# A change to a kernel

A Trainium2 kernel in raw Bass. Each change is traced through the code before it is run; then its result is given, and at the end why.

## The inputs

From the reference program:

~~~python
D_MODEL = 1024
BATCH = 1
SEQ = 1024
DEPTH = 1
DEC_BATCH = 1
DEC_SEQ = 64
PAST_LEN = 128
CHUNK = 64
HEAD_DIM = 64
MIX_WIDTH = D_MODEL
W_A = MIX_WIDTH // 2
W_B = MIX_WIDTH - W_A
H_A = W_A // HEAD_DIM
H_B = W_B // HEAD_DIM
N_PREV_CHUNKS = 8
BAND_CHUNKS = N_PREV_CHUNKS + 1
BAND_PAST = N_PREV_CHUNKS * CHUNK
REL_CLIP = 128
N_REL = 2 * REL_CLIP + 1
Q_BLOCK = 128
N_GROUPS = 4
EXPERTS_PER_GROUP = 8
N_EXPERTS = N_GROUPS * EXPERTS_PER_GROUP
TOP_K_IN_GROUP = 2
D_EXPERT = D_MODEL // 4
IN_COLS = 3 * W_A + H_A + 3 * W_B
SPLITS = (W_A, 2 * W_A, 3 * W_A, 3 * W_A + H_A, 3 * W_A + H_A + W_B, 3 * W_A + H_A + 2 * W_B)
N_MOD = 6
RMS_EPS = 1e-6
ATTN_SCALE = HEAD_DIM ** -0.5
FORGET_BIAS_INIT = 3.0
kernel_name = 'hymba_fox_chunkband_hmoe_stream_step'
~~~

The reference program's inputs, by name, type and shape:

~~~text
x_prompt: float32 [1, 1024, 1024]
x_sample: float32 [1, 64, 1024]
cache_k_a: float32 [1, 1, 128, 8, 64]
cache_v_a: float32 [1, 1, 128, 8, 64]
cache_logf_a: float32 [1, 1, 128, 8]
cache_k_b: float32 [1, 1, 128, 8, 64]
cache_v_b: float32 [1, 1, 128, 8, 64]
c_prompt: float32 [1, 1024]
c_sample: float32 [1, 1024]
w_ada: float32 [1, 1024, 6144]
b_ada: float32 [1, 6144]
norm_mix: float32 [1, 1024]
norm_ffn: float32 [1, 1024]
w_in: float32 [1, 1024, 3080]
b_fgate: float32 [1, 8]
rel_bias: float32 [1, 8, 257]
onorm_a: float32 [1, 512]
onorm_b: float32 [1, 512]
w_out: float32 [1, 1024, 1024]
w_router_group: float32 [1, 1024, 4]
b_router_group: float32 [1, 4]
w_router_expert: float32 [1, 1024, 32]
b_router_expert: float32 [1, 32]
w_gate: float32 [1, 32, 1024, 256]
w_up: float32 [1, 32, 1024, 256]
w_down: float32 [1, 32, 256, 1024]
norm_final: float32 [1024]
~~~

## The kernel

This version passes the check below. Parts that the changes do not touch are left out, as marked.

~~~python
from contextlib import ExitStack
import concourse.bass as bass
from concourse import mybir
F32 = mybir.dt.float32
F32R = mybir.dt.float32r
I32 = mybir.dt.int32
ALU = mybir.AluOpType
ACT = mybir.ActivationFunctionType
AX = mybir.AxisListType
P = 128
D = 1024
NC = D // P
SEQ, DEC, PAST = 1024, 64, 128
NT = SEQ // P
TOK = SEQ + DEC
HD = 64
# ... lines 17 to 19 left out
BAND_TILES = 5
BAND = BAND_TILES * P
NG, EPG, NE = 4, 8, 32
NR = NG + NE
DE = 256
# ... lines 25 to 37 stand in the diff
FAR = 1 << 20
BIG = 1e38
V_C, V_BADA, V_NMIX, V_ONORM, V_NFFN, V_END = 0, 16, 64, 72, 80, 88
K_ID, K_ONES = 0, P
K_PRIG = 2 * P
K_PRIE = K_PRIG + NG
# ... lines 44 to 50 stand in the diff
HALVES = 12
GROUP = 32
HELD = 4
# ... lines 54 to 57 left out
def alone(eng, sem, value, waited):
    eng.wait_ge(sem, value)
    eng.sem_inc(waited, 1)
def ahead(i, j, m):
    return (j + m) % 2, i + (j + m) // 2
def rep(ap, dim, n):
    a = ap.unsqueeze(dim)
    shape = list(a.shape)
    shape[dim] = n
    return a.to_broadcast(shape)
class Scope:
    def __init__(self, nc, ctx, name):
        self.nc, self.ctx, self.name = nc, ctx, name
        self.sems = []
    def sb(self, name, shape, dt=F32):
        return self.ctx.enter_context(self.nc.sbuf_tensor(f"{self.name}_{name}_sb", shape, dt))
    def ps(self, name, shape, dt=F32):
        return self.ctx.enter_context(self.nc.psum_tensor(f"{self.name}_{name}_ps", shape, dt))
    def sem(self, name):
        self.sems.append(self.ctx.enter_context(self.nc.semaphore(f"{self.name}_{name}_sem")))
        return self.sems[-1]
class Own:
    def __init__(self, eng, sem, base=0):
        self.eng, self.sem, self.base, self.n = eng, sem, base, 0
    def __call__(self, ins, wait=True):
        ins.then_inc(self.sem, 1)
        self.n += 1
        if wait:
            self.eng.wait_ge(self.sem, self.base + self.n)
def build(nc, a, o):
    with ExitStack() as ctx:
        keep = Scope(nc, ctx, "keep")
        consts = keep.sb("consts", [P, K_END])
        vecs = keep.sb("vecs", [P, V_END])
        mod = keep.sb("mod", [P, 6, NC, 2])
        rows_all = keep.sb("rows_all", [P, NT + 1, D])
        waited = keep.sem("waited")
        k = dict(
            waited=waited,
            consts=consts, vecs=vecs, mod=mod, rows_all=rows_all,
            forget=nc.dram_tensor("forget_bias", (8, KEYS), F32, kind="Internal").ap(),
            h2=nc.dram_tensor("h2_rows", (TOK, D), F32, kind="Internal").ap(),
            lists=nc.dram_tensor("lists", (LISTS, 4), I32, kind="Internal").ap(),
            yrows=nc.dram_tensor("expert_rows", (2 * TOK, D), F32, kind="Internal").ap(),
        )
        with ExitStack() as attention:
            hT = [attention.enter_context(nc.sbuf_tensor(f"hT_{n}", [P, NC, TOK], F32R)) for n in ("hi", "lo")]
            with ExitStack() as c:
                s = Scope(nc, c, "in")
                modulate_in(nc, s, a, o, k, hT)
                k["past"] = s.sems
            w_scope = Scope(nc, attention, "w_qkv")
            w = dict(raw=w_scope.sb("raw", [P, NC // 2, 3 * P]), hi=w_scope.sb("hi", [P, NC, 3 * P], F32R),
                     lo=w_scope.sb("lo", [P, NC, 3 * P], F32R))
            k["w_ld"], k["w_split"] = w_scope.sem("ld"), w_scope.sem("split")
            for group in ("fox", "band"):
                with ExitStack() as c:
# ... lines 115 to 121 stand in the diff
                experts(nc, Scope(nc, c2, "moe"), a, k)
            with ExitStack() as c2:
                finish(nc, Scope(nc, c2, "fin"), a, o, k, g2)
def modulation_rows(pe, w, sc, out):
    parts = P // GROUP
    for kc in range(NC):
        first = GROUP * (kc % parts)
        ins = pe.matmul(out[first:first + GROUP, :], sc[:, kc, :], w[:, kc, :], start=(kc < parts), stop=(kc >= NC - parts))
    return ins
def modulate_in(nc, s, a, o, k, hT):
    consts, vecs, mod = k["consts"], k["vecs"], k["mod"]
# ... lines 133 to 141 left out
    half = s.sb("minus_half", [P, 1])
# ... lines 143 to 153 left out
    xT_ps = [s.ps(f"xT{j}", [P, NC, P]) for j in range(2)]
    mod_ps = s.ps("mod", [P, 512])
# ... lines 156 to 164 left out
    xT_ready, xT_out_act, xT_out_dve = s.sem("xT_ready"), s.sem("xT_out_act"), s.sem("xT_out_dve")
# ... lines 166 to 169 left out
    own_dve, own_act = s.sem("own_dve"), s.sem("own_act")
# ... lines 171 to 195 left out
    def _(pool):
# ... lines 197 to 204 left out
        def lower(t, j):
            r = rows_of(t)
            pool.wait_ge(hi_done, t + 1)
            cols = bass.ds(t * P, r)
# ... lines 209 to 215 left out
    def _(act):
# ... lines 217 to 220 left out
        def load(t, j):
# ... lines 222 to 226 left out
        own = Own(act, own_act)
# ... lines 228 to 265 left out
    def _(pe):
        pe.wait_ge(silu_done, 1)
        ident = consts[:, K_ID:K_ID + P]
# ... lines 269 to 319 left out
    def _(dve):
        own = Own(dve, own_dve)
# ... lines 322 to 363 left out
        one = consts[0:8, K_ONES:K_ONES + 1]
# ... lines 365 to 371 left out
def unit_keys(group, t):
    if t == NT:
        return [(SEQ, PAST, "cache"), (SEQ + PAST, DEC, NT)]
    first = max(0, t - BAND_TILES + 1) if group == "band" else 0
    return [(b * P, P, b) for b in range(first, t + 1)]
def attend(nc, s, group, a, o, k, hT, w):
    fox = group == "fox"
    consts, rows_all, waited = k["consts"], k["rows_all"], k["waited"]
    g = 0 if fox else 1
    ident = consts[:, K_ID:K_ID + P]
# ... lines 382 to 405 left out
    slot = [t % 4 for t in range(NT)] + [1]
# ... lines 407 to 413 left out
        s.sem(n) for n in ("pT_ready", "pT_out", "o_ready", "oT_out", "back_ready", "rden_done", "o_out"))
# ... lines 415 to 492 left out
    def _(pe):
        with pe.Fori(0, PAIRS) as i:
            def rows(t):
# ... lines 496 to 498 left out
                last = max((v for v in range(t) if slot[v] == slot[t]), default=None)
# ... lines 500 to 541 left out
            def transpose(u):
                (t, h), kb = units[u], keys[u]
                r = rows_of(t)
                alone(pe, exp_done, UNITS * i + u + 1, waited)
                for b0, b1 in chunks[u]:
                    for b in range(b0, b1):
                        m = kb[b][1]
                        ins = pe.transpose(pT_ps[0:m, b, 0:r], probs[u % 2][0:r, b * P:b * P + m], ident[0:r, 0:r])
                    ins.then_inc(pT_ready, 1)
# ... lines 551 to 592 left out
    def _(dve):
# ... lines 594 to 598 left out
        with dve.Fori(0, PAIRS) as i:
# ... lines 600 to 604 left out
            def lower(t):
# ... lines 606 to 609 left out
                if t < TILES:
                    low = q_both[HD:P, :, t * P:t * P + r]
# ... lines 612 to 658 left out
    def _(act):
# ... lines 660 to 667 left out
        with act.Fori(0, PAIRS) as i:
# ... lines 669 to 675 left out
            def upper(t):
# ... lines 677 to 682 left out
                act.activation(k_hi[:, :, k0:k0 + r], bank[:, 2:4, :], ACT.Copy).then_inc(hi_done, 1)
            def exp(u):
                r, n = rows_of(units[u][0]), sum(b[1] for b in keys[u])
                act.wait_ge(max_done, UNITS * i + u + 1)
                act.activation(probs[u % 2][0:r, 0:n], probs[u % 2][0:r, 0:n], ACT.Exp, bias=nmax[0:r, u:u + 1],
                               scale=-1.0, accum_out=denom[0:r, u:u + 1]).then_inc(exp_done, 1)
            def columns_out(at):
                r = rows_of(ORDER[at])
                act.wait_ge(o_ready, TILES * i + at + 1)
                act.activation(oT[:, 0:r], o_ps[at % 2][:, 0:r], ACT.Copy).then_inc(oT_out, 1)
            def rows_out(at):
                t = ORDER[at]
                r = rows_of(t)
                act.wait_ge(back_ready, TILES * i + at + 1)
                act.wait_ge(rden_done, UNITS * i + 2 * at + 2)
                for h in range(2):
                    ins = act.activation(rows_all[0:r, t, bass.ds(i * P + (512 * g + HD * h), HD)],
                                         o_ps[at % 2][0:r, P + HD * h:P + HD * h + HD], ACT.Copy,
                                         scale=rden[0:r, 2 * at + h:2 * at + h + 1])
# ... lines 702 to 710 left out
            for u in range(UNITS):
# ... lines 712 to 715 left out
                elif u % 2 == 0 and u >= 2:
                    columns_out(u // 2 - 1)
# ... lines 718 to 724 stand in the diff
    w_out = s.sb("w_out", [P, NC, D])
    w_r = s.sb("w_r", [P, NC, NR])
    b_r = s.sb("b_r", [P, NR])
    earlier = s.sb("earlier", [P, P])
    g1, sh2, a2 = (s.sb(n, [P, 2, D]) for n in ("gate1_rows", "shift2_rows", "scale2_rows"))
    a2col = s.sb("a2col", [P, NC, 2])
    half = s.sb("minus_half", [P, 2 * NG * 2])
    x = s.sb("x", [P, D])
# ... lines 733 to 739 left out
    h2 = s.sb("h2", [P, D])
# ... lines 741 to 754 left out
    oh = s.sb("oh", [P, 2, NE])
    dv, ev, den = s.sb("dv", [P, 1]), s.sb("ev", [P, 1]), s.sb("den", [P, 1])
    picked = s.sb("picked", [P, NE])
    before = s.sb("before", [P, NE])
    slot = s.sb("slot", [P, NE])
    junk = s.sb("junk", [P, NE])
    slot_f = s.sb("slot_f", [P, 2])
# ... lines 762 to 773 stand in the diff
    ld, gate_cols, gate_ready, gate_out = s.sem("ld"), s.sem("gate_cols"), s.sem("gate_ready"), s.sem("gate_out")
    half_set, scaled, zeroed = s.sem("half_set"), s.sem("scaled"), s.sem("zeroed")
    osq_done, hms_done, hr_done, on_ready = s.sem("osq_done"), s.sem("hms_done"), s.sem("hr_done"), s.sem("on_ready")
    oT_ready, oT_out, y_ready, y_used = s.sem("oT_ready"), s.sem("oT_out"), s.sem("y_ready"), s.sem("y_used")
    x_ld, x1_done, xsq_done, ms_done, rstd_done = (s.sem(n) for n in ("x_ld", "x1_done", "xsq_done", "ms_done", "rstd_done"))
    scaled_h2, h2_ready, h2_stored = s.sem("scaled_h2"), s.sem("h2_ready"), s.sem("h2_stored")
# ... lines 780 to 786 stand in the diff
    GATES = [(G1, g1), (SH2, sh2), (SC2, a2), (G2, g2)]
    LOOP = range(0, NT - 3)
    def over_steps(eng, step):
        for n in range(-3, 0):
            step(n)
        with eng.Fori(LOOP.start, LOOP.stop) as n:
# ... lines 793 to 800 left out
    def _(sp):
        sp.dma_start(w_out[:, :, :], a["w_out"]).then_inc(ld, 16)
        sp.dma_start(w_r[:, :, :], a["w_r"]).then_inc(ld, 16)
        sp.dma_start(b_r[:, :], rep(a["b_r"], 0, P)).then_inc(ld, 16)
        sp.dma_start(earlier[:, :], a["consts"][:, K_BEFORE:K_BEFORE + P]).then_inc(ld, 16)
        def step(n):
            t = n + 1
            if live(t):
                r = rows_of(t)
                sp.wait_ge(x1_done, t)
                sp.dma_start(x[0:r, :], xs if r == DEC else xp[bass.ds(t * P, P), :]).then_inc(x_ld, 16)
            if live(n):
                r = rows_of(n)
                sp.wait_ge(h2_ready, n + 1)
                sp.dma_start(k["h2"][bass.ds(n * P, r), :], h2[0:r, :]).then_inc(h2_stored, 16)
        over_steps(sp, step)
        sp.wait_ge(h2_stored, 16 * (NT + 1))
    @block.gpsimd
    def _(pool):
# ... lines 820 to 825 stand in the diff
                t, r = n + 1, rows_of(n + 1)
                pool.wait_ge(x_ld, 16 * (t + 1))
                pool.wait_ge(y_used, t + 1)
                pool.tensor_tensor(tile_rows(t, r), y[0:r, :], x[0:r, :], ALU.add).then_inc(x1_done, 1)
            if live(n + 3):
                t, r = n + 3, rows_of(n + 3)
                pool.wait_ge(hms_done, t + 1)
                pool.tensor_tensor(hr[0:r, :], hs[0:r, :], half[0:r, :], ALU.pow).then_inc(hr_done, 1)
            if live(n + 1):
                t, r = n + 1, rows_of(n + 1)
                pool.wait_ge(ms_done, t + 1)
                pool.tensor_tensor(rstd[0:r, :], ms[0:r, :], half[0:r, 0:1], ALU.pow).then_inc(rstd_done, 1)
                pool.wait_ge(scaled_h2, t + 1)
                pool.tensor_tensor(h2[0:r, :], h2[0:r, :], sh2[0:r, cond_of(t), :], ALU.add).then_inc(h2_ready, 1)
            if live(n):
                r = rows_of(n)
                alone(pool, slots_done, n + 1, waited)
                for pick in range(2):
                    pool.indirect_dma_start(k["lists"], bass.IndirectOffsetOnAxis(ap=slot_i[0:r, pick:pick + 1], axis=0),
                                            entry[0:r, pick, :], None, bounds_check=LISTS - 1, oob_is_err=False)\
# ... lines 846 to 851 stand in the diff
        for n, (sec, _) in enumerate(GATES):
            for cond in range(2):
# ... lines 854 to 857 left out
                for c in range(NC):
                    col = a2col[:, c, cond:cond + 1] if sec == SC2 else mod[:, sec, c, cond:cond + 1]
# ... lines 860 to 885 left out
        def route(t):
# ... lines 887 to 892 left out
        def positions(t):
# ... lines 894 to 897 left out
            pe.matmul(pos_ps[0:r, 0:NE], ones[:, 0:r], before[:, :], start=False, stop=True).then_inc(pos_ready, 1)
        def step(n):
# ... lines 900 to 903 left out
            if live(n):
                route(n)
# ... lines 906 to 908 left out
                positions(n)
        over_steps(pe, step)
# ... lines 911 to 921 stand in the diff
            _, dst = GATES[m // 2]
            src = (oT_ps, h2T_ps)[m % 2]
            act.wait_ge(gate_ready, m + 1)
            act.activation(dst[:, m % 2, :], src[:, :, :].rearrange("p c n -> p (c n)"), ACT.Copy).then_inc(gate_out, 1)
        def step(n):
            if live(n):
                r = rows_of(n)
                act.wait_ge(h2T_ready, n + 1)
                act.activation(h2T[:, :, 0:r], h2T_ps[:, :, 0:r], ACT.Copy).then_inc(h2T_out, 1)
            if live(n + 2):
                r = rows_of(n + 2)
                act.wait_ge(oT_ready, n + 3)
                act.activation(oT[:, :, 0:r], oT_ps[:, :, 0:r], ACT.Copy).then_inc(oT_out, 1)
# ... lines 935 to 951 left out
    def _(dve):
# ... lines 953 to 958 left out
        dve.tensor_copy(tok[:, :, :], consts[:, K_TOK:K_TOK + 4].rearrange("p (a b) -> p a b", a=2)).then_inc(w_own, 1)
# ... lines 960 to 963 left out
        def gated(t):
# ... lines 965 to 967 left out
            dve.tensor_tensor(y[0:r, :], y_ps[0:r, :], g1[0:r, cond_of(t), :], ALU.mult).then_inc(y_used, 1)
# ... lines 969 to 994 left out
        def pick(t):
# ... lines 996 to 1007 left out
            own(dve.scalar_tensor_tensor(em[0:r, :].rearrange("p (g e) -> p g e", g=NG), rep(pen[0:r, :], 2, EPG), 1e30,
                                         lg[0:r, NG:NR].rearrange("p (g e) -> p g e", g=NG), ALU.mult, ALU.add),
                wait=False)
# ... lines 1011 to 1023 left out
            dve.wait_ge(listed, 32 * t)
# ... lines 1025 to 1054 left out
        index = consts[:, K_TOK:K_TOK + 1]
        own = Own(dve, g_own)
        dve.wait_ge(cnt_ready, 1)
        cnt = pos_ps[:, 64:64 + NE]
        one = ones[:, 0:2 * NE]
        own(dve.tensor_scalar(nb_i[:, :], cnt, float(BLOCK - 1), None, ALU.add))
        own(dve.tensor_scalar(nb_i[:, :], nb_i[:, :], 6, None, ALU.logical_shift_right))
        own(dve.tensor_copy(nb[:, 1, :], nb_i[:, :]))
# ... lines 1063 to 1154 stand in the diff
        if dn is not None:
            eng.dma_start(dn, a["w_dn"][bass.ds(ex, 1)].rearrange("a p k n -> p (a k) n")).then_inc(dn_sem, 16)
    @block.sync
# ... lines 1158 to 1235 stand in the diff
            pe.wait_ge(hidden_done, p + 1)
# ... lines 1237 to 1332 stand in the diff
    ya, yb = s.sb("ya", [P, TILES, D]), s.sb("yb", [P, TILES, D])
    squares = s.sb("squares", [P, D])
    ms, rstd = s.sb("ms", [P, TILES]), s.sb("rstd", [P, TILES])
    half = s.sb("minus_half", [P, 1])
    norm = s.sb("norm", [P, D])
# ... lines 1338 to 1341 left out
        s.sem(n) for n in ("summed", "gated", "x_done", "sq_done", "ms_done", "rstd_done", "out_ready"))
    block = s.ctx.enter_context(nc.Block())
    @block.sync
    def _(sp):
        for t in range(TILES):
            r = rows_of(t)
            sp.dma_start(ya[0:r, t, :], k["yrows"][t * P:t * P + r, :]).then_inc(y_ld[t], 16)
            sp.dma_start(yb[0:r, t, :], k["yrows"][t * P + TOK:t * P + TOK + r, :]).then_inc(y_ld[t], 16)
            if t == 0:
                sp.dma_start(norm[:, :], rep(a["norm_final"], 0, P)).then_inc(norm_ld, 16)
# ... lines 1352 to 1358 left out
    def _(pool):
        pool.memset(half[:, :], -0.5).then_inc(half_set, 1)
        pool.wait_ge(half_set, 1)
        for t in range(TILES):
            r = rows_of(t)
            pool.wait_ge(sq_done, t + 1)
            pool.tensor_scalar(ms[0:r, t:t + 1], ms[0:r, t:t + 1], 1.0 / D, EPS, ALU.mult, ALU.add).then_inc(ms_done, 1)
            pool.wait_ge(ms_done, t + 1)
            pool.tensor_tensor(rstd[0:r, t:t + 1], ms[0:r, t:t + 1], half[0:r, :], ALU.pow).then_inc(rstd_done, 1)
# ... lines 1368 to 1375 left out
    def _(dve):
        def residual(t):
# ... lines 1378 to 1384 left out
            dve.tensor_tensor(y, y, rows_all[0:r, t, :], ALU.add).then_inc(x_done, 1)
# ... lines 1386 to 1396 left out
def constants():
# ... lines 1398 to 1401 left out
    c[:, K_CAUSAL:K_CAUSAL + P] = np.where(j <= i, 0.0, NEG)
    c[:, K_BEFORE:K_BEFORE + P] = i < j
    c[:, K_ONES:K_ONES + P] = 1.0
    c[:, K_PRIG:K_PRIG + NG] = NG - np.arange(NG)
    c[:, K_PRIE:K_PRIE + NE] = NE - np.arange(NE)
# ... lines 1407 to 1412 stand in the diff
    import concourse.bacc as bacc
    from concourse.bass_utils import run_bass_kernel_spmd
# ... lines 1415 to 1424 left out
    vecs = np.concatenate([
# ... lines 1426 to 1467 left out
~~~

## The check

Each version is built for the chip and then run in the instruction-level simulator with its race detector on. The run must end, and the outputs must be finite and agree with the reference within bounds. A version can fail by a data race, a semaphore race, a deadlock, NaN or inf, wrong values, a read of memory that it has not written, or a refusal by the build. The simulator fills memory that was never written with NaN and refuses most reads of bytes that still belong to an earlier tile.

## Change 1, to the kernel above

~~~diff
--- before.py
+++ after.py
@@ -25,13 +25,14 @@
 BLOCK = 64
 NBLK = (2 * TOK + NE * (BLOCK - 1)) // BLOCK
 ROUNDS = (NBLK + 3) // 4
-QUADS = (ROUNDS + 1) // 2
 REGION = TOK
 DUMMY = NE * REGION
 LISTS = DUMMY + P
-SLOTS = 3
-T_START, T_EXPERT, T_SLOT, T_NEED, T_HELD, T_FREE, T_ROUNDS, T_LOADS = 0, 2 * P, 3 * P, 4 * P, 5 * P, 6 * P, 7 * P, 7 * P + 1
-TABLE = 7 * P + 2
+SLOTS = 2
+STEPS = 2 * ROUNDS
+LOOK = STEPS + 4
+T_FIRST, T_EXPERT, T_ROUNDS, T_SLOT, T_NEED, T_HELD, T_FREE, T_LOADS = 0, P, 2 * P, 3 * P, 4 * P, 5 * P, 6 * P, 7 * P
+EARLY, TABLE = 2 * P + 1, 7 * P + 1
 SCALE = HD ** -0.5
 EPS = 1e-6
 NEG = -1e30 / SCALE
@@ -44,7 +45,8 @@
 K_BASE = K_PRIE + NE
 K_TOK = K_BASE + NE
 K_SUM = K_TOK + 4
-K_END = K_SUM + 2
+K_FOLD = K_SUM + 2
+K_END = K_FOLD + 1
 K_CAUSAL, K_BEFORE = K_END, K_END + P
 K_ALL = K_END + 2 * P
 SH1, SC1, G1, SH2, SC2, G2 = range(6)
@@ -115,7 +117,12 @@
                     attend(nc, Scope(nc, c, group), group, a, o, k, hT, w)
         with ExitStack() as c:
             g2 = c.enter_context(nc.sbuf_tensor("gate2_rows", [P, 2, D], F32))
-            k["table"] = c.enter_context(nc.sbuf_tensor("block_table", [1, TABLE], I32))
+            route = Scope(nc, c, "route")
+            k["route"] = dict(
+                table=route.sb("table", [1, TABLE], I32), at=route.sb("at", [P, LOOK], I32),
+                nb=route.sb("nb", [P, 2, NE]), some=route.sb("some", [P, 2 * NE]), ended=route.sb("ended", [P, 2 * NE]),
+                done=route.sb("done", [P, 2, 2 * NE]), steps=route.sb("steps", [P, 1]), cols=route.sb("cols", [P, 8]),
+                x=[route.sb(f"x{j}", [P, D]) for j in range(2)])
             with ExitStack() as c2:
                 mix_out(nc, Scope(nc, c2, "mix"), a, o, k, g2)
             with ExitStack() as c2:
@@ -718,7 +725,7 @@
             columns_out(TILES - 1)
             rows_out(TILES - 1)
 def mix_out(nc, s, a, o, k, g2):
-    consts, vecs, mod, rows_all, table = k["consts"], k["vecs"], k["mod"], k["rows_all"], k["table"]
+    consts, vecs, mod, rows_all, route = k["consts"], k["vecs"], k["mod"], k["rows_all"], k["route"]
     waited = k["waited"]
     ident = consts[:, K_ID:K_ID + P]
     ones = consts[:, K_ONES:K_ONES + P]
@@ -762,12 +769,10 @@
     slot_i = s.sb("slot_i", [P, 2], I32)
     tok = s.sb("tok", [P, 2, 2])
     entry = s.sb("entry", [P, 2, 4], I32)
-    nb_i, half_i, rounds_i = s.sb("nb_i", [P, NE], I32), s.sb("half_i", [P, 1], I32), s.sb("rounds_i", [P, 1], I32)
-    nb = s.sb("nb", [P, 2, NE])
-    first, some, ended, rank = (s.sb(n, [P, 2 * NE]) for n in ("first", "some", "ended", "rank"))
-    done, spare = s.sb("done", [P, 2 * NE]), s.sb("spare", [P, 2 * NE])
-    steps, beyond, at, passed, over, place = (s.sb(n, [P, 1]) for n in ("steps", "beyond", "at", "passed", "over", "place"))
-    cols = s.sb("cols", [P, 9])
+    table, nb, some, ended, done, steps, cols = (route[n] for n in ("table", "nb", "some", "ended", "done", "steps", "cols"))
+    nb_i, half_i = s.sb("nb_i", [P, NE], I32), s.sb("half_i", [P, 1], I32)
+    beyond, spare = s.sb("beyond", [P, 1]), s.sb("spare", [P, 2, 2 * NE])
+    place, at, passed, over = (s.sb(n, [P, 2]) for n in ("place", "at", "passed", "over"))
     oT_ps, h2T_ps = s.ps("oT", [P, NC, P]), s.ps("h2T", [P, NC, P])
     y_ps = s.ps("y", [P, D])
     lg_ps, pos_ps = s.ps("lg", [P, 512]), s.ps("pos", [P, 512])
@@ -780,7 +785,7 @@
     h2T_ready, h2T_out, lg_ready, lg_used = s.sem("h2T_ready"), s.sem("h2T_out"), s.sem("lg_ready"), s.sem("lg_used")
     dg_done, eg_done, dv_done, ev_done = s.sem("dg_done"), s.sem("eg_done"), s.sem("dv_done"), s.sem("ev_done")
     picked_done, pos_ready, slots_done, listed = (s.sem(n) for n in ("picked_done", "pos_ready", "slots_done", "listed"))
-    cols_done, table_ready = s.sem("cols_done"), s.sem("table_ready")
+    cols_done, table_ready, x_zeroed = s.sem("cols_done"), s.sem("table_ready"), s.sem("x_zeroed")
     cnt_ready, own_dve, w_own, g_own = s.sem("cnt_ready"), s.sem("own_dve"), s.sem("w_own"), s.sem("g_own")
     xp, xs = a["x_prompt"][0], a["x_sample"][0]
     block = s.ctx.enter_context(nc.Block())
@@ -820,6 +825,8 @@
         pool.memset(half[:, :], -0.5).then_inc(half_set, 1)
         pool.memset(entry[:, :, :], 0).then_inc(zeroed, 1)
         pool.memset(before[:, :], 0.0).then_inc(zeroed, 1)
+        for j in range(2):
+            pool.memset(route["x"][j][:, :], 0.0).then_inc(x_zeroed, 1)
         pool.wait_ge(half_set, 1)
         def step(n):
             if live(n + 1):
@@ -846,6 +853,7 @@
                         .then_inc(listed, 16)
         over_steps(pool, step)
         pool.wait_ge(listed, 32 * (NT + 1))
+        pool.wait_ge(x_zeroed, 2)
     @block.tensor
     def _(pe):
         pe.wait_ge(gate_cols, 1)
@@ -911,11 +919,14 @@
         pe.wait_ge(slots_done, NT + 1)
         pe.matmul(pos_ps[:, 64:64 + NE], ones, before[:, :], start=True, stop=True).then_inc(cnt_ready, 1)
         pe.wait_ge(cols_done, 1)
-        for n in range(7):
-            pe.matmul(y_ps[0:1, n * P:(n + 1) * P], cols[:, n:n + 1], ident, start=True, stop=True)
-        for n in range(2):
-            ins = pe.matmul(y_ps[0:1, 7 * P + n:7 * P + n + 1], cols[:, 7 + n:8 + n], ident[:, 0:1], start=True, stop=True)
-        ins.then_inc(table_ready, 1)
+        for m in range(2):
+            lane = slice(BLOCK * m, BLOCK * m + BLOCK)
+            pe.matmul(lg_ps[lane, 0:LOOK], cols[:, m:m + 1].to_broadcast([P, BLOCK]), ident[:, 0:LOOK],
+                      start=True, stop=True)
+        for m in range(2):
+            pe.matmul(y_ps[0:1, m * P:(m + 1) * P], cols[:, 2 + m:3 + m], ident, start=True, stop=True)
+        pe.matmul(y_ps[0:1, T_ROUNDS:T_ROUNDS + 1], cols[:, 4:5], ident[:, 0:1], start=True, stop=True)\
+          .then_inc(table_ready, 1)
     @block.scalar
     def _(act):
         for m in range(2 * len(GATES)):
@@ -1063,92 +1074,84 @@
         own(dve.scalar_tensor_tensor(nb[:, 0, :], nb[:, 1, :], 1.0, nb[:, 1, :], ALU.is_gt, ALU.mult))
         own(dve.tensor_tensor(nb[:, 1, :], nb[:, 1, :], nb[:, 0, :], ALU.subtract))
         blocks = nb[:, :, :].rearrange("p a n -> p (a n)")
-        own(dve.tensor_scalar(some[:, :], blocks, 0.0, None, ALU.is_gt))
         own(dve.tensor_tensor_scan(ended[:, :], one, blocks, 0.0, ALU.mult, ALU.add))
-        own(dve.tensor_tensor_scan(rank[:, :], one, some[:, :], 0.0, ALU.mult, ALU.add))
-        own(dve.tensor_tensor(first[:, :], ended[:, :], blocks, ALU.subtract))
-        total = ended[:, 2 * NE - 1:2 * NE]
-        own(dve.tensor_scalar(half_i[:, :], total, 1.0, None, ALU.add))
+        own(dve.tensor_scalar(half_i[:, :], ended[:, 2 * NE - 1:2 * NE], 1.0, None, ALU.add))
         own(dve.tensor_scalar(half_i[:, :], half_i[:, :], 1, None, ALU.logical_shift_right))
         own(dve.tensor_copy(steps[:, :], half_i[:, :]))
-        own(dve.tensor_scalar(rounds_i[:, :], steps[:, :], 1.0, None, ALU.add))
-        own(dve.tensor_scalar(rounds_i[:, :], rounds_i[:, :], 1, None, ALU.logical_shift_right))
-        own(dve.tensor_copy(cols[:, 7:8], rounds_i[:, :]))
-        own(dve.scalar_tensor_tensor(spare[:, :], first[:, :], steps[:, 0:1], some[:, :], ALU.is_lt, ALU.mult))
-        own(dve.tensor_reduce(cols[:, 8:9], spare[:, :], AX.X, ALU.add))
         own(dve.tensor_scalar(beyond[:, :], index, steps[:, 0:1], float(P), ALU.is_ge, ALU.mult))
-        for lane in range(2):
-            own(dve.tensor_tensor(place[:, :], index, (beyond, steps)[lane][:, :], ALU.add))
-            own(dve.tensor_scalar(done[:, :], ended[:, :], place[:, 0:1], None, ALU.is_le))
-            own(dve.tensor_reduce(at[:, :], done[:, :], AX.X, ALU.add))
-            own(dve.tensor_tensor_reduce(spare[:, :], done[:, :], blocks, 1.0, 0.0, ALU.mult, ALU.add, passed[:, :]))
-            own(dve.tensor_tensor(passed[:, :], place[:, :], passed[:, :], ALU.subtract))
-            own(dve.tensor_scalar(passed[:, :], passed[:, :], float(BLOCK), None, ALU.mult))
-            own(dve.tensor_scalar(over[:, :], at[:, :], float(NE), -float(NE), ALU.is_ge, ALU.mult))
-            own(dve.tensor_tensor(at[:, :], at[:, :], over[:, :], ALU.add))
-            own(dve.scalar_tensor_tensor(passed[:, :], at[:, :], float(REGION), passed[:, :], ALU.mult, ALU.add))
-            own(dve.tensor_scalar(cols[:, lane:lane + 1], passed[:, :], float(DUMMY), None, ALU.min))
-            if lane == 1:
-                own(dve.tensor_scalar(cols[:, 2:3], at[:, :], float(NE - 1), None, ALU.min))
-            else:
-                own(dve.tensor_tensor_reduce(spare[:, :], done[:, :], some[:, :], 1.0, 0.0, ALU.mult, ALU.add, place[:, :]))
-                own(dve.tensor_scalar(place[:, :], place[:, :], 1.0, None, ALU.add))
-                own(dve.tensor_tensor(cols[:, 4:5], place[:, :], cols[:, 8:9], ALU.min))
-                own(dve.tensor_scalar(place[:, :], cols[:, 4:5], -1.0, None, ALU.add))
-                own(dve.tensor_scalar(half_i[:, :], place[:, :], 86.0, None, ALU.mult))
-                own(dve.tensor_scalar(half_i[:, :], half_i[:, :], 8, None, ALU.logical_shift_right))
-                own(dve.tensor_copy(over[:, :], half_i[:, :]))
-                own(dve.scalar_tensor_tensor(cols[:, 3:4], over[:, :], -float(SLOTS), place[:, :], ALU.mult, ALU.add))
-        own(dve.tensor_scalar(done[:, :], rank[:, :], index, None, ALU.is_le))
-        own(dve.tensor_reduce(at[:, :], done[:, :], AX.X, ALU.add))
+        dve.tensor_tensor(place[:, 0:1], index, beyond[:, :], ALU.add)
+        own(dve.tensor_tensor(place[:, 1:2], index, steps[:, :], ALU.add))
+        own(dve.tensor_tensor(done[:, :, :], rep(ended[:, :], 1, 2), rep(place[:, :], 2, 2 * NE), ALU.is_le))
+        own(dve.tensor_tensor(spare[:, :, :], done[:, :, :], rep(blocks, 1, 2), ALU.mult), wait=False)
+        own(dve.tensor_reduce(at[:, :], done[:, :, :], AX.X, ALU.add))
+        own(dve.tensor_reduce(passed[:, :], spare[:, :, :], AX.X, ALU.add), wait=False)
         own(dve.tensor_scalar(over[:, :], at[:, :], float(NE), -float(NE), ALU.is_ge, ALU.mult))
+        own(dve.tensor_tensor(passed[:, :], place[:, :], passed[:, :], ALU.subtract), wait=False)
         own(dve.tensor_tensor(at[:, :], at[:, :], over[:, :], ALU.add))
-        own(dve.tensor_scalar(cols[:, 5:6], at[:, :], float(NE - 1), None, ALU.min))
-        own(dve.tensor_scalar(done[:, :], rank[:, :], -1.0, index, ALU.add, ALU.is_le))
-        own(dve.tensor_tensor_reduce(spare[:, :], done[:, :], blocks, 1.0, 0.0, ALU.mult, ALU.add, passed[:, :]))
-        dve.tensor_tensor(cols[:, 6:7], passed[:, :], steps[:, :], ALU.min).then_inc(cols_done, 1)
+        own(dve.scalar_tensor_tensor(passed[:, :], at[:, :], float(REGION // BLOCK), passed[:, :], ALU.mult, ALU.add))
+        own(dve.tensor_scalar(cols[:, 0:2], passed[:, :], float(BLOCK), float(DUMMY), ALU.mult, ALU.min), wait=False)
+        own(dve.tensor_scalar(cols[:, 2:4], at[:, :], float(NE - 1), None, ALU.min), wait=False)
+        own(dve.tensor_scalar(half_i[:, :], steps[:, :], 1.0, None, ALU.add))
+        own(dve.tensor_scalar(half_i[:, :], half_i[:, :], 1, None, ALU.logical_shift_right))
+        dve.tensor_copy(cols[:, 4:5], half_i[:, :]).then_inc(cols_done, 1)
         dve.wait_ge(table_ready, 1)
-        own(dve.tensor_copy(table[:, :], y_ps[0:1, 0:TABLE]))
+        own(dve.tensor_scalar(route["at"][:, :], lg_ps[:, 0:LOOK], consts[:, K_FOLD:K_FOLD + 1], None, ALU.add), wait=False)
+        own(dve.tensor_copy(table[:, 0:EARLY], y_ps[0:1, 0:EARLY]))
 def experts(nc, s, a, k):
-    consts, table, waited = k["consts"], k["table"], k["waited"]
+    consts, waited, route = k["consts"], k["waited"], k["route"]
+    table, nb, some, ended, done, steps, cols = (route[n] for n in ("table", "nb", "some", "ended", "done", "steps", "cols"))
+    at, x = route["at"], route["x"]
     ident = consts[:, K_ID:K_ID + P]
+    index = consts[:, K_TOK:K_TOK + 1]
     a_gu, a_dn = s.sb("a_gu", [P, SLOTS, NC, 2 * DE]), s.sb("a_dn", [P, SLOTS, 2, D])
-    b_gu = [s.sb(f"b_gu{j}", [P, NC, 2 * DE]) for j in range(2)]
-    b_dn = [s.sb(f"b_dn{j}", [P, 2, D]) for j in range(2)]
-    listing = [s.sb(f"listing{j}", [P, 4], I32) for j in range(2)]
-    entry = [s.sb(f"entries{r}", [P, 4], I32) for r in range(4)]
-    x = [s.sb(f"x{j}", [P, D]) for j in range(2)]
+    b_gu = [s.sb(f"b_gu{j}", [P, NC, 2 * DE]) for j in range(3)]
+    b_dn = [s.sb(f"b_dn{j}", [P, 2, D]) for j in range(3)]
+    entry = s.sb("entries", [P, LOOK, 4], I32)
     xT = s.sb("xT", [P, NC, P])
     gate = s.sb("gate", [P, DE])
     hidden = s.sb("hidden", [P, DE])
     hT = s.sb("hT", [P, 2, P])
     y = [s.sb(f"y{j}", [P, D]) for j in range(2)]
+    rank, first, held = (s.sb(n, [P, 2 * NE]) for n in ("rank", "first", "held"))
+    ahead_i = s.sb("ahead_i", [P, 1], I32)
+    count, over = s.sb("count", [P, 1]), s.sb("over", [P, 1])
     xT_ps = s.ps("xT", [P, NC, P])
     gu_ps = [s.ps(f"gu{j}", [P, 512]) for j in range(2)]
     hT_ps = s.ps("hT", [P, 512])
     y_ps = s.ps("y", [P, D])
-    listed, gathered, scattered, gu_ld, dn_ld = (
-        [s.sem(f"{n}{j}") for j in range(2)] for n in ("listed", "gathered", "scattered", "gu_ld", "dn_ld"))
+    listed, gathered, scattered = ([s.sem(f"{n}{j}") for j in range(2)] for n in ("listed", "gathered", "scattered"))
+    gu_ld, dn_ld = ([s.sem(f"{n}{j}") for j in range(3)] for n in ("gu_ld", "dn_ld"))
     slot_ld = [s.sem(f"slot_ld{n}") for n in range(SLOTS)]
-    loaded, copied = s.sem("loaded"), s.sem("copied")
-    cleared, xT_ready, xT_out_act, xT_out_dve = (s.sem(n) for n in ("cleared", "xT_ready", "xT_out_act", "xT_out_dve"))
+    own_dve, cols_done, table_ready, table_set = s.sem("own_dve"), s.sem("cols_done"), s.sem("table_ready"), s.sem("table_set")
+    loaded, xT_ready, xT_out_act, xT_out_dve = (s.sem(n) for n in ("loaded", "xT_ready", "xT_out_act", "xT_out_dve"))
     gu_ready, gate_done, hidden_done, hT_ready, hT_out = (
         s.sem(n) for n in ("gu_ready", "gate_done", "hidden_done", "hT_ready", "hT_out"))
     y_ready, y_out_act, y_out_dve = s.sem("y_ready"), s.sem("y_out_act"), s.sem("y_out_dve")
     block = s.ctx.enter_context(nc.Block())
     LANE = [slice(BLOCK * m, BLOCK * m + BLOCK) for m in range(2)]
     def look(eng, first, n, low, high):
-        return eng.value_load(table[0:1, bass.ds(n + first, 1)], min_val=low, max_val=high)
-    def steps(eng, body):
+        return eng.value_load(table[0:1, first + n:first + n + 1], min_val=low, max_val=high)
+    def in_rounds(eng, body):
         n = look(eng, T_ROUNDS, 0, 1, ROUNDS)
-        with eng.Fori(0, QUADS) as i:
-            for h in range(2):
-                with eng.If(2 * i + h < n):
-                    for j in range(2):
-                        body(4 * i + (2 * h + j), 2 * i + h, j, 2 * h + j, n)
+        for u in range(ROUNDS):
+            if u == 0:
+                body(0, n)
+                body(1, n)
+            else:
+                with eng.If(n > u):
+                    body(2 * u, n)
+                    body(2 * u + 1, n)
                 with eng.Else():
                     eng.nop()
         return n
+    def following(eng, p, n, do):
+        if p // 2 == 0:
+            do()
+        elif p < STEPS:
+            with eng.If(n > p // 2):
+                do()
+            with eng.Else():
+                eng.nop()
     def weights(eng, ex, gu, dn, gu_sem, dn_sem):
         if gu is not None:
             eng.dma_start(gu, a["w_gu"][bass.ds(ex, 1)].rearrange("a p k n -> p (a k) n")).then_inc(gu_sem, 16)
@@ -1158,78 +1161,81 @@
     def _(sp):
         def load(m):
             r = m % SLOTS
-            weights(sp, look(sp, T_HELD, m, 0, NE - 1), a_gu[:, r, :, :], a_dn[:, r, :, :], slot_ld[r], slot_ld[r])
+            ex = look(sp, T_HELD, m, 0, NE - 1) if m else look(sp, T_FIRST, 0, 0, NE - 1)
+            weights(sp, ex, a_gu[:, r, :, :], a_dn[:, r, :, :], slot_ld[r], slot_ld[r])
         def landed(m):
             sp.wait_ge(slot_ld[m % SLOTS], 32 * (m // SLOTS + 1))
             sp.sem_inc(loaded, 1)
-        loads = look(sp, T_LOADS, 0, 1, NE)
         def where(m, body):
             with sp.If(loads > m):
                 body(m)
             with sp.Else():
                 sp.nop()
         def follow(m):
-            last = look(sp, T_FREE, m - SLOTS, 1, 2 * ROUNDS)
+            last = look(sp, T_FREE, m - SLOTS, 1, STEPS)
             alone(sp, y_ready, last, waited)
             load(m)
         load(0)
-        for m in range(1, SLOTS):
-            where(m, load)
+        sp.wait_ge(table_set, 1)
+        loads = look(sp, T_LOADS, 0, 1, NE)
         landed(0)
+        sp.wait_ge(gu_ld[1], 16)
+        where(1, load)
         for m in range(NE - 1):
             where(m + 1, landed)
             if m + SLOTS < NE:
                 where(m + SLOTS, follow)
     @block.gpsimd
     def _(pool):
-        for j in range(2):
-            pool.memset(x[j][:, :], 0.0).then_inc(cleared, 1)
-        pool.wait_ge(cleared, 2)
-        def gather(j, nth):
-            alone(pool, listed[j], 32 * (nth + 1), waited)
-            pool.indirect_dma_start(x[j][:, :], None, k["h2"], bass.IndirectOffsetOnAxis(ap=listing[j][:, 0:1], axis=0),
-                                    bounds_check=TOK - 1, oob_is_err=False).then_inc(gathered[j], 16)
-        def keep_entries(j, r):
-            pool.tensor_copy(entry[r][:, :], listing[j][:, :]).then_inc(copied, 1)
-        for p in range(3):
-            if p == 2:
-                pool.wait_ge(xT_ready, 1)
-            gather(p % 2, p // 2)
-            keep_entries(p % 2, p)
-        def body(p, u, j, r, n):
+        def listing(p):
+            pool.indirect_dma_start(entry[:, p, :], None, k["lists"], bass.IndirectOffsetOnAxis(ap=at[:, p:p + 1], axis=0),
+                                    bounds_check=LISTS - 1, oob_is_err=False).then_inc(listed[p % 2], 16)
+        def gather(p):
+            pool.wait_ge(listed[p % 2], 16 * (p // 2 + 1))
+            pool.indirect_dma_start(x[p % 2][:, :], None, k["h2"], bass.IndirectOffsetOnAxis(ap=entry[:, p, 0:1], axis=0),
+                                    bounds_check=TOK - 1, oob_is_err=False).then_inc(gathered[p % 2], 16)
+        listing(0)
+        listing(1)
+        gather(0)
+        listing(2)
+        gather(1)
+        listing(3)
+        pool.wait_ge(xT_ready, 1)
+        gather(2)
+        def body(p, n):
             pool.wait_ge(xT_ready, p + 2)
-            gather(1 - j, u + (j + 1))
+            gather(p + 3)
             pool.wait_ge(y_out_act, p + 1)
-            alone(pool, y_out_dve, p + 1, waited)
-            alone(pool, copied, p + 1, waited)
-            pool.indirect_dma_start(k["yrows"], bass.IndirectOffsetOnAxis(ap=entry[r][:, 1:2], axis=0), y[j][:, :], None,
-                                    bounds_check=2 * TOK - 1, oob_is_err=False).then_inc(scattered[j], 16)
-            alone(pool, scattered[1 - j], 16 * (u + j), waited)
-            keep_entries(1 - j, (r + 3) % 4)
-        n = steps(pool, body)
+            pool.wait_ge(y_out_dve, p + 1)
+            pool.indirect_dma_start(k["yrows"], bass.IndirectOffsetOnAxis(ap=entry[:, p, 1:2], axis=0), y[p % 2][:, :], None,
+                                    bounds_check=2 * TOK - 1, oob_is_err=False).then_inc(scattered[p % 2], 16)
+            listing(p + 4)
+        n = in_rounds(pool, body)
         alone(pool, scattered[0], 16 * n, waited)
         alone(pool, scattered[1], 16 * n, waited)
         alone(pool, gathered[0], 16 * n + 32, waited)
         alone(pool, gathered[1], 16 * n + 16, waited)
+        alone(pool, listed[0], 16 * n + 32, waited)
+        alone(pool, listed[1], 16 * n + 32, waited)
     @block.tensor
     def _(pe):
-        def transpose_x(j, u):
-            pe.wait_ge(gathered[j], 16 * (u + 1))
+        def transpose_x(p):
+            pe.wait_ge(gathered[p % 2], 16 * (p // 2 + 1))
             for c in range(NC):
-                ins = pe.transpose(xT_ps[:, c, :], x[j][:, c * P:(c + 1) * P], ident)
+                ins = pe.transpose(xT_ps[:, c, :], x[p % 2][:, c * P:(c + 1) * P], ident)
             ins.then_inc(xT_ready, 1)
-        def gate_up(p, u, j):
+        def gate_up(p):
             slot = look(pe, T_SLOT, p, 0, SLOTS - 1)
             need = look(pe, T_NEED, p, 1, NE)
             alone(pe, loaded, need, waited)
-            alone(pe, gu_ld[j], 16 * (u + 1), waited)
-            alone(pe, xT_out_act, p + 1, waited)
+            pe.wait_ge(gu_ld[p % 3], 16 * (p // 3 + 1))
+            pe.wait_ge(xT_out_act, p + 1)
             pe.wait_ge(xT_out_dve, p + 1)
             for c in range(NC):
-                pe.matmul(gu_ps[j][LANE[0], :], xT[:, c, LANE[0]],
+                pe.matmul(gu_ps[p % 2][LANE[0], :], xT[:, c, LANE[0]],
                           a_gu[:, bass.ds(slot, 1), c, :].rearrange("p a n -> p (a n)"),
                           start=(c == 0), stop=(c == NC - 1))
-                ins = pe.matmul(gu_ps[j][LANE[1], :], xT[:, c, LANE[1]], b_gu[j][:, c, :],
+                ins = pe.matmul(gu_ps[p % 2][LANE[1], :], xT[:, c, LANE[1]], b_gu[p % 3][:, c, :],
                                 start=(c == 0), stop=(c == NC - 1))
             ins.then_inc(gu_ready, 1)
         def transpose_hidden(p):
@@ -1237,96 +1243,148 @@
             for c in range(2):
                 ins = pe.transpose(hT_ps[:, c * P:(c + 1) * P], hidden[:, c * P:(c + 1) * P], ident)
             ins.then_inc(hT_ready, 1)
-        def down(p, u, j):
+        def down(p):
             slot = look(pe, T_SLOT, p, 0, SLOTS - 1)
-            alone(pe, dn_ld[j], 16 * (u + 1), waited)
-            alone(pe, hT_out, p + 1, waited)
-            alone(pe, y_out_act, p, waited)
-            pe.wait_ge(y_out_dve, p)
+            pe.wait_ge(dn_ld[p % 3], 16 * (p // 3 + 1))
+            pe.wait_ge(hT_out, p + 1)
+            if p:
+                pe.wait_ge(y_out_act, p)
+                pe.wait_ge(y_out_dve, p)
             for n in range(2):
-                cols = slice(512 * n, 512 * n + 512)
+                half = slice(512 * n, 512 * n + 512)
                 for c in range(2):
-                    pe.matmul(y_ps[LANE[0], cols], hT[:, c, LANE[0]],
-                              a_dn[:, bass.ds(slot, 1), c, cols].rearrange("p a n -> p (a n)"),
+                    pe.matmul(y_ps[LANE[0], half], hT[:, c, LANE[0]],
+                              a_dn[:, bass.ds(slot, 1), c, half].rearrange("p a n -> p (a n)"),
                               start=(c == 0), stop=(c == 1))
-                    ins = pe.matmul(y_ps[LANE[1], cols], hT[:, c, LANE[1]], b_dn[j][:, c, cols],
+                    ins = pe.matmul(y_ps[LANE[1], half], hT[:, c, LANE[1]], b_dn[p % 3][:, c, half],
                                     start=(c == 0), stop=(c == 1))
             ins.then_inc(y_ready, 1)
-        transpose_x(0, 0)
-        gate_up(0, 0, 0)
-        transpose_x(1, 0)
-        def body(p, u, j, r, n):
-            gate_up(p + 1, u + j, 1 - j)
-            transpose_hidden(p)
-            transpose_x(j, u + 1)
-            down(p, u, j)
-        steps(pe, body)
+        pe.wait_ge(cols_done, 1)
+        for m in range(4):
+            pe.matmul(y_ps[0:1, m * P:(m + 1) * P], cols[:, m:m + 1], ident, start=True, stop=True)
+        pe.matmul(y_ps[0:1, 4 * P:4 * P + 1], cols[:, 4:5], ident[:, 0:1], start=True, stop=True).then_inc(table_ready, 1)
+        transpose_x(0)
+        pe.wait_ge(table_set, 1)
+        gate_up(0)
+        transpose_x(1)
+        def body(p, n):
+            if p % 2 == 0:
+                gate_up(p + 1)
+                transpose_hidden(p)
+                transpose_x(p + 2)
+            elif p + 1 < STEPS:
+                with pe.If(n > p // 2 + 1):
+                    gate_up(p + 1)
+                    transpose_hidden(p)
+                    transpose_x(p + 2)
+                with pe.Else():
+                    transpose_hidden(p)
+            else:
+                transpose_hidden(p)
+            down(p)
+        in_rounds(pe, body)
     @block.scalar
     def _(act):
-        def lists(p, j):
-            for m in range(2):
-                start = look(act, T_START + P * m, p, 0, DUMMY)
-                act.dma_start(listing[j][LANE[m], :], k["lists"][bass.ds(start, BLOCK), :]).then_inc(listed[j], 16)
         def expert(p):
             return look(act, T_EXPERT, p, 0, NE - 1)
+        def load_gu(p, ex):
+            weights(act, ex, b_gu[p % 3][:, :, :], None, gu_ld[p % 3], None)
+        def load_dn(p, ex):
+            weights(act, ex, None, b_dn[p % 3][:, :, :], None, dn_ld[p % 3])
         def move_xT(p):
             act.wait_ge(xT_ready, p + 1)
             act.activation(xT[:, 0:4, :], xT_ps[:, 0:4, :], ACT.Copy).then_inc(xT_out_act, 1)
-        def silu(p, j):
+        def silu(p):
             act.wait_ge(gu_ready, p + 1)
-            act.wait_ge(hidden_done, p)
-            act.activation(gate[:, :], gu_ps[j][:, 0:DE], ACT.Silu).then_inc(gate_done, 1)
+            if p:
+                act.wait_ge(hidden_done, p)
+            act.activation(gate[:, :], gu_ps[p % 2][:, 0:DE], ACT.Silu).then_inc(gate_done, 1)
         for p in range(2):
-            lists(p, p)
-            weights(act, expert(p), b_gu[p][:, :, :], b_dn[p][:, :, :], gu_ld[p], dn_ld[p])
+            ex = expert(p)
+            load_gu(p, ex)
+            load_dn(p, ex)
         move_xT(0)
-        act.wait_ge(copied, 1)
-        lists(2, 0)
-        silu(0, 0)
+        n = look(act, T_ROUNDS, 0, 1, ROUNDS)
+        ex = expert(2)
+        def third():
+            load_gu(2, ex)
+            load_dn(2, ex)
+        following(act, 2, n, third)
+        silu(0)
         move_xT(1)
-        act.wait_ge(copied, 2)
-        lists(3, 1)
-        def body(p, u, j, r, n):
-            with act.If(u + 1 < n):
-                weights(act, expert(p + 2), b_gu[j][:, :, :], None, gu_ld[j], None)
-            with act.Else():
-                act.sem_inc(gu_ld[j], 16)
-            move_xT(p + 2)
-            alone(act, copied, p + 3, waited)
-            lists(p + 4, j)
+        def body(p, n):
+            ex = expert(p + 3) if p + 3 < STEPS else None
+            following(act, p + 3, n, lambda: load_gu(p + 3, ex))
+            if p % 2 == 0:
+                move_xT(p + 2)
+            else:
+                following(act, p + 2, n, lambda: move_xT(p + 2))
             act.wait_ge(y_ready, p + 1)
-            alone(act, copied, p + 1, waited)
-            act.activation(y[j][:, 0:512], y_ps[:, 0:512], ACT.Copy, scale=entry[r][:, 2:3].bitcast(F32))               .then_inc(y_out_act, 1)
-            with act.If(u + 1 < n):
-                weights(act, expert(p + 2), None, b_dn[j][:, :, :], None, dn_ld[j])
-            with act.Else():
-                act.nop()
-            silu(p + 1, 1 - j)
-            alone(act, scattered[1 - j], 16 * (u + j), waited)
-        n = steps(act, body)
-        alone(act, listed[0], 32 * n + 64, waited)
-        alone(act, listed[1], 32 * n + 64, waited)
+            if p >= 2:
+                act.wait_ge(scattered[p % 2], 16 * (p // 2))
+            act.activation(y[p % 2][:, 0:512], y_ps[:, 0:512], ACT.Copy, scale=entry[:, p, 2:3].bitcast(F32))\
+               .then_inc(y_out_act, 1)
+            following(act, p + 3, n, lambda: load_dn(p + 3, ex))
+            if p % 2 == 0:
+                silu(p + 1)
+            else:
+                following(act, p + 1, n, lambda: silu(p + 1))
+        in_rounds(act, body)
     @block.vector
     def _(dve):
+        own = Own(dve, own_dve)
+        blocks = nb[:, :, :].rearrange("p a n -> p (a n)")
+        one = consts[:, K_ONES:K_ONES + 2 * NE]
+        own(dve.tensor_scalar(some[:, :], blocks, 0.0, None, ALU.is_gt))
+        own(dve.tensor_tensor(first[:, :], ended[:, :], blocks, ALU.subtract), wait=False)
+        own(dve.tensor_tensor_scan(rank[:, :], one, some[:, :], 0.0, ALU.mult, ALU.add))
+        own(dve.scalar_tensor_tensor(first[:, :], first[:, :], steps[:, 0:1], some[:, :], ALU.is_lt, ALU.mult))
+        own(dve.tensor_reduce(cols[:, 4:5], first[:, :], AX.X, ALU.add), wait=False)
+        own(dve.tensor_tensor(held[:, :], done[:, 0, :], some[:, :], ALU.mult))
+        own(dve.tensor_reduce(count[:, :], held[:, :], AX.X, ALU.add))
+        own(dve.scalar_tensor_tensor(cols[:, 1:2], count[:, :], 1.0, cols[:, 4:5], ALU.add, ALU.min))
+        own(dve.tensor_scalar(ahead_i[:, :], cols[:, 1:2], 1.0, None, ALU.add))
+        own(dve.tensor_scalar(ahead_i[:, :], ahead_i[:, :], 1, None, ALU.bitwise_and))
+        own(dve.tensor_copy(cols[:, 0:1], ahead_i[:, :]))
+        own(dve.tensor_scalar(held[:, :], rank[:, :], index, None, ALU.is_le))
+        own(dve.tensor_reduce(count[:, :], held[:, :], AX.X, ALU.add))
+        own(dve.tensor_scalar(over[:, :], count[:, :], float(NE), -float(NE), ALU.is_ge, ALU.mult))
+        own(dve.tensor_tensor(count[:, :], count[:, :], over[:, :], ALU.add))
+        own(dve.tensor_scalar(cols[:, 2:3], count[:, :], float(NE - 1), None, ALU.min))
+        own(dve.tensor_scalar(held[:, :], rank[:, :], -1.0, index, ALU.add, ALU.is_le))
+        own(dve.tensor_tensor(held[:, :], held[:, :], blocks, ALU.mult))
+        own(dve.tensor_reduce(count[:, :], held[:, :], AX.X, ALU.add))
+        dve.tensor_tensor(cols[:, 3:4], count[:, :], steps[:, :], ALU.min).then_inc(cols_done, 1)
+        dve.wait_ge(table_ready, 1)
+        dve.tensor_copy(table[:, T_SLOT:TABLE], y_ps[0:1, 0:4 * P + 1]).then_inc(table_set, 1)
         def move_xT(p):
             dve.wait_ge(xT_ready, p + 1)
             dve.tensor_copy(xT[:, 4:8, :], xT_ps[:, 4:8, :]).then_inc(xT_out_dve, 1)
-        def gate_times_up(p, j):
+        def gate_times_up(p):
             dve.wait_ge(gate_done, p + 1)
-            dve.wait_ge(hT_ready, p)
-            dve.tensor_tensor(hidden[:, :], gate[:, :], gu_ps[j][:, DE:2 * DE], ALU.mult).then_inc(hidden_done, 1)
+            if p:
+                dve.wait_ge(hT_ready, p)
+            dve.tensor_tensor(hidden[:, :], gate[:, :], gu_ps[p % 2][:, DE:2 * DE], ALU.mult).then_inc(hidden_done, 1)
         move_xT(0)
-        gate_times_up(0, 0)
+        gate_times_up(0)
         move_xT(1)
-        def body(p, u, j, r, n):
+        def body(p, n):
             dve.wait_ge(hT_ready, p + 1)
             dve.tensor_copy(hT[:, :, :], hT_ps[:, 0:2 * P].rearrange("p (c n) -> p c n", c=2)).then_inc(hT_out, 1)
-            move_xT(p + 2)
+            if p % 2 == 0:
+                move_xT(p + 2)
+            else:
+                following(dve, p + 2, n, lambda: move_xT(p + 2))
             dve.wait_ge(y_ready, p + 1)
-            alone(dve, copied, p + 1, waited)
-            dve.tensor_scalar(y[j][:, 512:1024], y_ps[:, 512:1024], entry[r][:, 2:3].bitcast(F32), None, ALU.mult)               .then_inc(y_out_dve, 1)
-            gate_times_up(p + 1, 1 - j)
-        steps(dve, body)
+            if p >= 2:
+                dve.wait_ge(scattered[p % 2], 16 * (p // 2))
+            dve.tensor_scalar(y[p % 2][:, 512:1024], y_ps[:, 512:1024], entry[:, p, 2:3].bitcast(F32), None, ALU.mult)\
+               .then_inc(y_out_dve, 1)
+            if p % 2 == 0:
+                gate_times_up(p + 1)
+            else:
+                following(dve, p + 1, n, lambda: gate_times_up(p + 1))
+        in_rounds(dve, body)
 def finish(nc, s, a, o, k, g2):
     rows_all = k["rows_all"]
     TILES = NT + 1
@@ -1407,6 +1465,7 @@
     c[:, K_BASE:K_BASE + NE] = REGION * np.arange(NE)
     c[:, K_TOK:K_TOK + 4] = np.arange(P)[:, None] + np.array([0, 0, 0, TOK])
     c[:, K_SUM:K_SUM + 2] = i % GROUP == np.arange(2)
+    c[:, K_FOLD:K_FOLD + 1] = i % BLOCK
     return c
 def kernel(**inputs):
     import numpy as np
~~~

### Trace

1. Hunks in order.
 - Constants: `QUADS` goes, `SLOTS = 2`, `STEPS`, `LOOK`, a new table layout, `EARLY`/`TABLE`.
 - `K_FOLD` adds a consts column; `constants()` fills it.
 - `build`: the `route` scope holds table, at, nb, some, ended, done, steps, cols and x[2].
 - `mix_out`: buffers re-declared, `x_zeroed` added, Pool memsets of x, PE folding into `lg_ps` and `y_ps`, and a shorter DVE chain.
 - `experts`: weight buffers b are 3 deep and a is 2 deep. Listings become indirect DMAs. Half of the table is built here (`cols_done`, `table_ready`, `table_set`). Rounds are unrolled under `If`.

2. Numbers. NBLK = 4192//64 = 65, ROUNDS = 17, STEPS = 34, LOOK = 38. At most 33 steps are real. The table has starts 0, 128, 256, then 384, 512, 640, 768, 896; TABLE = 897. The late copy `table[:, T_SLOT:TABLE]` is 513 wide and matches `y_ps[0:1, 0:4 * P + 1]`. The early copy is 257 wide: cols 2, 3 and 4 land at 0, 128 and 256. Layout agrees.

3. DVE chain in `mix_out`. `place[:, 0:1]` carries no increment; is it complete before `done` reads it? The next `own` on `place[:, 1:2]` is waited for, and the Trainium skill (PSUM page) calls VectorE's queue strict FIFO. The kept ACT loop in `rows_out` also increments only on its last instruction. `spare` is unwaited, but the wait after `at` counts it too. `passed` (reduce) is covered by the wait on `over`, and the subtraction by the wait on `at`. `cols[:, 0:4]` are covered by the two `half_i` waits. Every in-place operand was waited for.

4. Values. REGION//BLOCK = 17 exactly, so (at*17 + passed)*64 equals the old at*1088 + passed*64. For a place past the end, at = 64 becomes 32, and 544*64 = 34816 = DUMMY, capped there. Shapes: `rep(ended,1,2)` and `rep(place,2,64)` are both [P,2,64], and reductions give [P,2]. Correct.

5. Fold matmul. out[i,j] is the sum over p of cols[p,m]*ident[p,j], which is cols[j,m], on partitions 0-63 and 64-127. The stationary operand has a zero free step over 64 columns, with the partitions coming from dim 0. Output starts at partitions 0 and 64 are 32-aligned, and 38 columns fit one bank. Does PE overwrite `lg_ps` while DVE reads it? PE waits `cols_done`, which follows DVE's route work. DVE then waits `table_ready`, on PE's last matmul. `route["at"]` is at most 34816+63, below LISTS. K_FOLD lies inside K_END; the load of consts is in lines left out, but its extents elsewhere are symbolic.

6. Names. `route = k["route"]` and PE's `def route(t)` meet only inside PE's function, which reads `cols` and never indexes `route`. Pool uses `route["x"]`, and no such def is printed for Pool or DVE. `steps` the function became `in_rounds`; no stale call remains.

7. x initial contents. A gather skips out-of-range rows, so x needs zeros first. Pool memsets both and waits `x_zeroed` 2 before the mix block ends.

8. Late table in `experts`. `first` is covered by the wait on `rank`; `cols[:, 4:5]` by the wait on `held`. Slot = (need+1)&1 = (need-1)%2, right for SLOTS = 2. Reuses of `held` and `count` each follow a waited reader. Past the last step need = loads. PE writes `y_ps` after `cols_done`, and `down(0)` is behind `table_set`. PE and SP read late entries only after `table_set`; ACT and Pool read only entries below 257, written in `mix_out`. SP's first load uses T_FIRST[0], the same expert as HELD[0].

9. SP with two slots. Order: load 0, landed 0, load 1, landed 1, follow 2, landed 2, follow 3. `follow(2)` waits y_ready >= FREE[0]. Before that `down`, PE needs at most `gate_up` with load 1, already landed. Likewise `follow(3)` needs load 2, landed. No cycle. The added `sp.wait_ge(gu_ld[1], 16)` depends on ACT's prologue DMA alone. Can the second DMA on gu_ld[1] (p = 4) help meet it? That one is issued in body(1) after `silu(1)`, which needs `gate_up(1)`, which waited for the full 16. So the wait cannot be met by a mixture.

10. Trip counts for n rounds. Transposes: 0, 1, then p+2 for even p, and p+2 for odd p only if a round follows. Total 2n+1. ACT and DVE `move_xT` match. The last Pool wait, p = 2n-1, asks xT_ready 2n+1: reached. Gathers run 0..2n+2: n+2 even, n+1 odd, matching 16n+32 and 16n+16. Listings run 0..2n+3: n+2 each, matching 16n+32. At n = 17 the largest column is 37, below 38. With n = 1, body(1) takes PE's Else and `following` skips. p = 33 takes the plain branch.

11. Are two DMAs ever in flight on one semaphore? `listing(p+4)` follows `gather(p+2)`'s wait on the same parity. `listing(2)` follows the wait of `gather(0)`. `gather(p+3)` follows xT_ready p+2, behind PE's gathered wait. `scatter(p)` follows y_out, whose writers waited scattered for p-2. gu_ld and dn_ld reuse follows PE's wait for p. None of these overlap.

12. Buffer reuse. `load_gu(p+3)` overwrites b_gu[p%3] after ACT passed gu_ready p+1. `load_dn(p+3)` follows y_ready p+1. x[(p+1)%2] is rewritten after transpose p+1. xT is rewritten after xT_ready p+3, behind `gate_up(p+1)` in PE order. gu_ps[(p+1)%2] is reused after hidden_done p; hT_ps after hT_out p; y_ps after both y_out waits; y[p%2] after scattered 16*(p//2). `entry[:, p, 2:3]` is read after y_ready p+1, which rests on gathered p and so on listed p. All ordered.

13. Progress. Body p on PE needs gather(p+2), issued in body(p-1) or the prologue. ACT issues loads before waiting y_ready, and PE issues `transpose_x(p+2)` before `down(p)`, while ACT and DVE move p+2 before y_ready. `silu(p+1)` and `gate_times_up(p+1)` come after the y copies and need `gate_up(p+1)`, earlier on PE. No cycle.

14. Removed `alone` calls leave up to four consecutive `wait_ge` before a matmul and plain waits before indirect DMAs. Two plain waits in a row occur in kept lines; the Trainium skill does not say anything of a limit. This stays a small risk of a build refusal.

15. Space in `experts`. Weights: 32768+16384+49152+24576 = 122880, equal to the old 49152+24576+32768+16384. Growth is about 3 KiB. The sum with rows_all 36864, g2 8192, x 8192, y 8192 and the rest is near 200,000 bytes, against about 212,992. `mix_out` grows by about 8 KiB; its total cannot be formed. PSUM in `experts` is still 7 banks.

16. Weighing. No fault found. The riskiest new access is ACT and DVE reading `entry[:, p, 2:3]` with no direct wait on `listed`. It closes by `pool.wait_ge(listed[p % 2], 16 * (p // 2 + 1))` ahead of the gather that y_ready depends on. What remains is the builder's handling of the waits and broadcast weights, and the unseen mix total. The forecast is a pass.

Verdict before the run: it passes the check (chance of passing: 83 in 100).

### Result

The version passed the check. It also gave the right result on a Trainium2 chip.

## Why change 1 passed

A near version deadlocked:

~~~text
DeadlockException: Deadlock detected!
simulate(): machine quiescent with 5 timeline(s) still parked — deadlock:
  The program has branches, so an instruction said to be still to come may never run.
  Core 0: PL is stuck at I-7373 (EventSemaphore): moe_gathered1_sem (Sem232) is 224 and must be >= 240. PL I-7242 (DMACopy, kernel.py:1196) would have added 16, but PL has gone past it and it hasn't run.
[cut]
~~~

From that version to this one (the hunks that bear on the fault; 9 others are left out):

~~~diff
--- before.py
+++ after.py
@@ -1212,10 +1210,12 @@
             pool.indirect_dma_start(k["yrows"], bass.IndirectOffsetOnAxis(ap=entry[:, p, 1:2], axis=0), y[p % 2][:, :], None,
                                     bounds_check=2 * TOK - 1, oob_is_err=False).then_inc(scattered[p % 2], 16)
-            listing(p + 5)
+            listing(p + 4)
         n = in_rounds(pool, body)
         alone(pool, scattered[0], 16 * n, waited)
         alone(pool, scattered[1], 16 * n, waited)
-        alone(pool, gathered[0], 16 * n + 16, waited)
-        alone(pool, gathered[1], 16 * n + 32, waited)
+        alone(pool, gathered[0], 16 * n + 32, waited)
+        alone(pool, gathered[1], 16 * n + 16, waited)
+        alone(pool, listed[0], 16 * n + 32, waited)
+        alone(pool, listed[1], 16 * n + 32, waited)
     @block.tensor
     def _(pe):
~~~

The easiest place to break is Pool's drain after `in_rounds`, because the two parities gather unequally. The prologue gathers 0, 1 and 2. `body` issues `gather(p + 3)` for p up to 2n-1, so the indices run from 0 to 2n+2. That gives n+2 even gathers and n+1 odd ones. `alone(pool, gathered[0], 16 * n + 32, waited)` and `alone(pool, gathered[1], 16 * n + 16, waited)` ask for exactly those totals.

The near version had the two constants swapped. Its message, `moe_gathered1_sem` "is 224 and must be >= 240", fits n = 13: 16·14 = 224 was delivered, while 16·13+32 = 240 was asked. The "DMACopy" that "would have added 16" is likely a gather in a round skipped by `eng.If(n > u)`. The other four parked timelines are not named; they likely wait for Pool at the block's end.

The rule comes from code and message: a final wait may ask only for increments that the prologue and the rounds taken have issued. The swapped wait on `gathered[0]` was met too early, leaving the last even gather unawaited; whether that alone would be reported is not run. The passing version also drains `listed`: indices 0 to 2n+3 give n+2 per parity, hence `16 * n + 32` twice.

The trace in hindsight. Step 10 decided it: "n+2 even, n+1 odd, matching 16n+32 and 16n+16" is the count that the near version got wrong. Recounted, its numbers hold. One clause of step 13 is too broad: "ACT issues loads before waiting y_ready" holds for `load_gu(p + 3)` only, since `load_dn(p + 3)` comes after ACT's wait on `y_ready` and its copy of y. The conclusion stands, because `down(p + 3)` comes three steps later on PE. Step 16 named the read of `entry[:, p, 2:3]` as riskiest, whereas the near run points at the drain; step 10 had closed that one. Step 3 rested on the FIFO queue for the completion of the uncounted write of `place[:, 0:1]`. Steps 5, 14, 15 and 16 left open the load of the wider consts, consecutive waits, the total of `mix_out`, and the broadcast stationary operand. The build, the simulator and the reported chip run settle these for this version.

To carry over. When a pipelined loop with a runtime trip count has its prefetch distance or prologue changed, count the issues per semaphore parity for n rounds and compare each final wait with its own total.
